# A change to a kernel

A Trainium2 kernel in raw Bass. Each change is traced through the code before it is run; then its result is given, and at the end why.

## The inputs

From the reference program:

~~~python
D_MODEL = 1024
BATCH = 1
SEQ = 1024
DEPTH = 2
GRID_W = 64
EPS = 1e-6
A_HEADS = 8
A_HEAD_DIM = D_MODEL // 16
A_WIDTH = A_HEADS * A_HEAD_DIM
CONV_WIDTH = 3
B_GROUPS = 4
B_GROUP_DIM = D_MODEL // 8
B_WIDTH = B_GROUPS * B_GROUP_DIM
EVEN_IN = 4 * A_WIDTH + 2 * B_WIDTH
EVEN_MIX = A_WIDTH + B_WIDTH
HEAD_DIM = 128
N_HEADS = D_MODEL // HEAD_DIM
N_KV_HEADS = N_HEADS // 4
Q_WIDTH = N_HEADS * HEAD_DIM
KV_WIDTH = N_KV_HEADS * HEAD_DIM
ODD_IN = 2 * Q_WIDTH + 2 * KV_WIDTH
ROPE_THETA = 10000.0
Q_BLOCK = 128
N_EVEN = (DEPTH + 1) // 2
N_ODD = DEPTH // 2
DEPTH_2 = 1
D_MIX = 2 * D_MODEL
D_POOL = D_MIX // 2
D_MLSTM = D_MIX - D_POOL
POOL_WINDOWS = (2, 4, 8, 16)
N_POOL_GROUPS = len(POOL_WINDOWS)
POOL_GROUP_DIM = D_POOL // N_POOL_GROUPS
N_HEADS_2 = 4
HEAD_DIM_2 = D_MLSTM // N_HEADS_2
QKV_BLOCK = 4
N_QKV_BLOCKS = D_MLSTM // QKV_BLOCK
CONV_WIDTH_2 = 5
CHUNK = 128
N_DIRS = 2
NEG_INF = -1e30
_drawn_inputs = setup_inputs
def setup_inputs(seed=0):
    out = dict(first_inputs(seed))
    for name, value in second_inputs(seed + 1).items():
        if name != "x":
            out[name + "_2"] = value
    return out
def setup_inputs(seed=0):
    import zlib
    import numpy as np
    out = dict(_drawn_inputs(seed))
    spreads = {}
    factors = {'norm_odd': 8.0, 'q_gain': 8.0, 'k_gain': 8.0, 'conv_b_2': 4.996}
    for name, (base, spread) in spreads.items():
        noise = np.random.default_rng([zlib.crc32(name.encode()), seed]).standard_normal(out[name].shape)
        drawn = base * np.exp(spread * noise) if base else spread * noise
        out[name] = __import__('jax').numpy.asarray(drawn.astype(out[name].dtype))
    for name, factor in factors.items():
        out[name] = (out[name] * factor).astype(out[name].dtype)
    return out
~~~

## The kernel

This version passes the check below. Parts that the changes do not touch are left out, as marked.

~~~python
from contextlib import ExitStack
import numpy as np
import concourse.bass as bass
from concourse import mybir
P = 128
S = 1024
D = 1024
KT = D // P
HALF = 512
EPS = 1e-6
F32 = mybir.dt.float32
F32R = mybir.dt.float32r
# ... lines 13 to 17 left out
HEADS, KV_HEADS = 8, 2
GROUP = HEADS // KV_HEADS
QT = S // P
# ... lines 21 to 46 left out
    def link(instruction, semaphore=None):
        semaphore = step if semaphore is None else semaphore
        instruction.then_inc(semaphore, 1)
        count[id(semaphore)] = count.get(id(semaphore), 0) + 1
        eng.wait_ge(semaphore, count[id(semaphore)])
# ... lines 52 to 55 left out
def build(nc, x_t, weight_units, channel_params, ident_in, dft_d, dft_s, rope, edge, block_mask,
          qkv_blocks, gate_w, gate_b, pool_w, reset_mask, out):
    ctx = ExitStack()
    with ctx:
        def sem(name):
            return ctx.enter_context(nc.semaphore(name))
# ... lines 62 to 67 left out
        y2_dram = dram("y2_dram", [KT, P, S])
        y3_dram = dram("y3_dram", [2 * KT, P, S])
        mz_dram = dram("mz_dram", [KT, P, S])
        gate_dram = dram("gate_dram", [16, S])
        bm_dram = dram("bm_dram", [2 * MH, S])
        gr_dram = dram("gr_dram", [2 * MH, S])
        decay_dram = dram("decay_dram", [2 * MH, CH])
        at = [-(-nc.sbuf_base // 32) * 32]
        def keep(name, shape, dt=F32):
            tensor = nc.alloc_sbuf_tensor_at(name, shape, dt, offset=at[0])
            size = 4
            for n in shape[1:]:
                size *= n
            at[0] += -(-size // 32) * 32
            assert at[0] <= nc.sbuf_usable_end, name
# ... lines 83 to 89 stand in the diff
        gain2 = keep("gain2", [P, KT])
        gain_both = keep("gain_both", [P, KT])
        w_raw = keep("w_raw", [P, 3, KT * P])
        w_hi = keep("w_hi", [P, 2, KT * P], F32R)
        w_lo = keep("w_lo", [P, 2, KT * P], F32R)
        def col(name, i=0):
            return par[:, PARAMS[name] + i:PARAMS[name] + i + 1]
        op_start = at[0]
        op_hi = keep("op_hi", [P, KT, S], F32R)
        op_lo = keep("op_lo", [P, KT, S], F32R)
        phase_start = at[0]
        opb_hi = keep("opb_hi", [P, KT, S], F32R)
        opb_lo = keep("opb_lo", [P, KT, S], F32R)
        opb_raw = nc.alloc_sbuf_tensor_at("opb_raw", [P, KT, S], F32, offset=phase_start + 4 * S * KT)
        rest_start = at[0]
# ... lines 105 to 108 left out
        assert at[0] <= rstd_start
        rstd_a = nc.alloc_sbuf_tensor_at("rstd_a", [P, S], F32, offset=rstd_start)
        at[0] = phase_start
# ... lines 112 to 123 left out
        assert at[0] <= rest_start
        y1_in = [stage_y[:, 0, :], stage_y[:, 1, :], stage_y[:, 2, :],
                 sq_a[:, 0, :], sq_a[:, 1, :], acc_a[:, :], y_a[:, 0, :], y_a[:, 1, :]]
        at[0] = op_start
        pt_b_lo = nc.alloc_sbuf_tensor_at("pt_b_lo", [P, QT, 2 * P], F32R, offset=at[0])
        v_all = keep("v_all", [P, KV_HEADS, 2, QT, P], F32R)
        v_hi, v_lo = v_all[:, :, 0, :, :], v_all[:, :, 1, :, :]
        pt_hi = keep("pt_hi", [P, QT, 2 * P], F32R)
        pt_lo = keep("pt_lo", [P, QT, 2 * P], F32R)
        prob = keep("prob", [P, 2, S])
        rope_sb = keep("rope_sb", [P, 2, S])
        sz_q = keep("sz_q", [P, 2, S])
        y_b = keep("y_b", [P, 2, S])
        assert at[0] <= phase_start
        at[0] = rest_start
        q_hi = keep("q_hi", [P, 2, S], F32R)
        q_lo = keep("q_lo", [P, 2, S], F32R)
        pt_b_hi = nc.alloc_sbuf_tensor_at("pt_b_hi", [P, QT, 2 * P], F32R, offset=at[0])
# ... lines 142 to 150 stand in the diff
        sq_c = keep("sq_c", [P, 2, S])
        acc_c = keep("acc_c", [P, S])
        acc_g = keep("acc_g", [P, S])
        gw_eff = keep("gw_eff", [P, 2 * KT, 16])
        edge_sb = keep("edge_sb", [P, 4, 2, PAD])
        gb_sb = keep("gb_sb", [16, 1])
        rstd_c, rstd_g = acc_c, acc_g
        at[0] = op_start + 4 * S * (2 * KT - 4)
        bdt = keep("bdt", [P, 3 * KT, P])
        gw_sb = keep("gw_sb", [P, 3 * KT, 16])
        blocks_d = keep("blocks_d", [P, 3, KT, 4])
        bmask_d = keep("bmask_d", [P, 32])
        assert at[0] <= phase_start
        at[0] = phase_start
        u_rows = keep("u_rows", [P, KT, S + 4])
# ... lines 166 to 170 left out
        y_d_start = at[0]
# ... lines 172 to 174 left out
        at[0] = op_start
# ... lines 176 to 181 left out
        assert at[0] <= op_start + 4 * S * (2 * KT - 2)
        at[0] = op_start + 4 * S * (2 * KT - 2)
        mz_sb = keep("mz_sb", [P, 2, S])
        assert at[0] <= phase_start
        h_tok = [nc.alloc_sbuf_tensor_at(f"h_tok{h}", [P, CH, MD], F32, offset=phase_start + 8 * h * S)
                 for h in range(MH)]
        at[0] = phase_start + 4 * KT * (2 * S + 4)
        cq = nc.alloc_sbuf_tensor_at("cq", [P, 2, NDIR, 2, P], F32, offset=at[0] + 4 * KT * P)
# ... lines 190 to 200 left out
        rows_start = at[0]
        i_row = keep("i_row", [36, S])
        f_row = keep("f_row", [36, S])
        assert at[0] <= y_d_start
        at[0] = phase_start + 4 * KT * (2 * S + 4)
        b_row = keep("b_row", [36, S])
        a_row = keep("a_row", [36, S])
        at[0] = y_d_start + 4 * 2 * S
# ... lines 209 to 214 left out
        at[0] = rows_start
        g_rows = keep("g_rows", [32, S])
        at[0] = rows_start
        v_tok = keep("v_tok", [P, 2, CH, VE])
        at[0] += 4 * NDIR * MD
        assert at[0] >= max(phase_start + 4 * S * 3 * KT, y_d_start + 4 * 2 * S)
        bm_b = keep("bm_b", [P, NDIR, S])
        out_e = keep("out_e", [P, 2, S])
        at[0] = op_start
        o_hi = keep("o_hi", [P, 2 * KT, S], F32R)
        assert at[0] == phase_start
        xf = keep("xf", [P, KT, S])
        out_last = nc.alloc_sbuf_tensor_at("out_last", [P, 2, S], F32, offset=at[0] + 4 * S * (2 * KT - 2))
# ... lines 228 to 246 left out
        x_done = sem("x_done")
        half_done = sem("half_done")
        sq_ready, stat_done, rstd_ready = sem("sq_ready"), sem("stat_done"), sem("rstd_ready")
        acc_ready = sem("acc_ready")
        r_stored, r_loaded = sem("r_stored"), sem("r_loaded")
        hi_ready, op_ready = sem("hi_ready"), sem("op_ready")
        x_stored = sem("x_stored")
        y_in = [sem(f"y_in{i}") for i in range(KT)]
        y_made = sem("y_made")
        y_stored = [sem(f"y_stored{i}") for i in range(2)]
        dve_step, act_step = sem("dve_step"), sem("act_step")
        bu_ready, parts_ready, fft1_done = sem("bu_ready"), sem("parts_ready"), sem("fft1_done")
        spec_ready, fft2_done = sem("spec_ready"), sem("fft2_done")
        ax_ready, prod_done, szb_ready, sza_ready = sem("ax_ready"), sem("prod_done"), sem("szb_ready"), sem("sza_ready")
        zb_scaled, za_scaled = sem("zb_scaled"), sem("za_scaled")
# ... lines 262 to 267 stand in the diff
        szq_ready, s_done, neg_ready, exp_done = sem("szq_ready"), sem("s_done"), sem("neg_ready"), sem("exp_done")
        p_ready, t_done, pt_hi_ready, pt_ready = sem("p_ready"), sem("t_done"), sem("pt_hi_ready"), sem("pt_ready")
        pv_done, yq_done = sem("pv_done"), sem("yq_done")
        consts_d = sem("consts_d")
        bdt_ready, weff_done, weff_ready = sem("bdt_ready"), sem("weff_done"), sem("weff_ready")
        u_ready, conv_done, c_ready, gate_done, gate_ready, gate_stored = (
            sem("u_ready"), sem("conv_done"), sem("c_ready"), sem("gate_done"), sem("gate_ready"), sem("gate_stored"))
        pooled_ready, mix_done, szp_ready = sem("pooled_ready"), sem("mix_done"), sem("szp_ready")
        zp_scaled, mz_scaled = sem("zp_scaled"), sem("mz_scaled")
        pw_loaded = [sem(f"pw_loaded{i}") for i in range(2)]
        mz_ready = sem("mz_ready")
        mz_stored = [sem(f"mz_stored{i}") for i in range(2)]
        consts_e, rows_in = sem("consts_e"), sem("rows_in")
        rows_clear, bm_made, row_act, row_dve = sem("rows_clear"), sem("bm_made"), sem("row_act"), sem("row_dve")
        g_made, g_moved, decay_in = sem("g_made"), sem("g_moved"), sem("decay_in")
# ... lines 283 to 309 left out
            before = {"y1": 0, "y2": int(k < THROUGH["y1"]),
                      "y3": int(k % KT < THROUGH["y1"]) + int(k % KT < THROUGH["y2"])}[layer]
            return 16 * (before + k // KT + 1)
        def out_buffer(h):
            return out_e if h < LAST else out_last
        def side_bank(h, n):
            if h >= 1:
                return pair[1][:, 0:HALF]
            return (pair[1][:, 0:HALF], pair[1][:, HALF:S], aux[:, 0:HALF], aux[:, HALF:S],
                    pair[0][:, 0:HALF], pair[0][:, HALF:S])[n]
        def bank(job):
            return (job + (job >= BASE[5])) % 2
        def space(job):
            return aux[:, 0:S] if job == BASE[5] + 2 else pair[bank(job)][:, :]
        def updates(d):
            return pair[1][:, :] if d else aux[:, S:2 * S]
        DEFERRED = 4 * (HEADS - 1) - 1
        DEEP = QT * (HEADS - 1)
        def weights_of(m):
            return (pt_b_hi, pt_b_lo) if m > DEFERRED and m % 2 == 0 else (pt_hi, pt_lo)
        PREP = 6
        FIRST_PREP = (0, 1, 2, 4, 5, 3)
        def prep_bank(h, n):
            if h >= 1 or n in (0, 2):
                return aux[:, 0:S]
            return pair[0][:, :] if n == 5 else aux[:, S:2 * S]
        PREP_FROM = 1
        SCORES_AT = {7: (0, 8)}
        WEIGH_AT = (7, 8)
        LAST = MH - 1
        DECAY_AT = [{3: (0, 4), 4: (4, 8), 5: (8, 11), 6: (11, 14), 7: (14, 16)}] + \
            [{1: (0, 4), 2: (4, 8), 3: (8, 12), 6: (12, 16)}] * LAST
        SPREAD = {(0, 1): (0, 1), (0, 2): (2, 3, 4), (0, 3): (5, 6, 7)}
        OWN = {(1, 9): (4,), (1, 10): (3,), (1, 12): (2,), (1, 13): (5,), (1, 15): (1, 6), (0, 1): (0,), (0, 2): (7,)}
        AT_END = {(1, 9): (4,), (1, 10): (3,), (1, 12): (5,)}
        STATS_AT = [SPREAD] * (LAST - 1) + [OWN, AT_END]
# ... lines 346 to 359 left out
        def _(sp):
# ... lines 361 to 406 left out
            for h in range(HEADS):
                weights_to(min(BASE[2] + 11 + 2 * h, BASE[3] + 3))
                store_y("y2", h, y_b)
                if h == HEADS - 2:
# ... lines 411 to 413 left out
                    sp.wait_ge(s_done, QT * HEADS)
# ... lines 415 to 460 left out
            for t in range(KT):
# ... lines 462 to 464 left out
                if t == ROWS_AT:
# ... lines 466 to 471 left out
                    for d in range(NDIR):
                        for n, row in enumerate((a_row, t_row, f_row, b_row)):
# ... lines 474 to 493 left out
            def load_rows(h, half):
                if h >= 1:
                    sp.wait_ge(cq_ready, NDIR * ((CH - 1) * (h - 1) + (CH // 2 - 1 if half == 0 else CH - 1)))
                for d in range(NDIR):
                    cols = slice(0, HALF) if half == d else slice(HALF, S)
# ... lines 499 to 548 left out
            for half in range(2):
                cols = slice(half * HALF, (half + 1) * HALF)
# ... lines 551 to 556 left out
        def _(pool):
            def split(u):
# ... lines 559 to 564 left out
                pool.tensor_tensor(w_lo[:, u % 2, :], w_raw[:, u % 3, :], w_hi[:, u % 2, :],
                                   ALU.subtract).then_inc(w_split, 1)
            def split_begin(u):
# ... lines 568 to 570 left out
                pool.tensor_tensor(w_lo[:, u, 0:HALF], w_raw[:, u, 0:HALF], w_hi[:, u, 0:HALF],
                                   ALU.subtract).then_inc(w_half, 1)
            def split_rest(u):
# ... lines 574 to 576 left out
                pool.tensor_tensor(w_lo[:, u, HALF:S], w_raw[:, u, HALF:S], w_hi[:, u, HALF:S],
                                   ALU.subtract).then_inc(w_split, 1)
# ... lines 579 to 593 left out
            def scaled(h, n, d):
                c = n if d == 0 else CH - 1 - n
                cols = slice(c * P, (c + 1) * P)
# ... lines 597 to 619 left out
        def _(pe):
            def unit(u, job, hi, lo, layer, kt0=0, wait_operand=False, first=True, last=True, slots=None, read=None, between=None):
# ... lines 622 to 627 left out
                for k in range(KT):
                    if wait_operand:
                        pe.wait_ge(op_ready, OP0[layer] + kt0 + k + 1)
                    mm = unit_tile(u, job, hi, lo, k, kt0, first, last, slots)
# ... lines 632 to 636 left out
            def unit_tile(u, job, hi, lo, k, kt0=0, first=True, last=True, slots=None):
# ... lines 638 to 641 left out
                for n, (w, x, kx) in enumerate(((wh, hi, khi), (wh, lo, kt0 + k), (wl, hi, khi))):
                    for half in range(2):
                        cols = slice(half * HALF, (half + 1) * HALF)
# ... lines 645 to 648 left out
            def high_products(u, k, hi, slot, acc=None, first=True):
                acc = pair[bank(u)] if acc is None else acc
                for w in (w_hi, w_lo):
                    for half in range(2):
                        cols = slice(half * HALF, (half + 1) * HALF)
                        pe.matmul(acc[:, cols], w[:, u % 2, k * P:(k + 1) * P], hi[:, slot, cols],
                                  start=(first and k == 0 and w is w_hi), stop=False)
            def low_products(u, k, lo, last, acc=None, kt0=0):
                acc = pair[bank(u)] if acc is None else acc
                for half in range(2):
                    cols = slice(half * HALF, (half + 1) * HALF)
                    mm = pe.matmul(acc[:, cols], w_hi[:, u % 2, k * P:(k + 1) * P], lo[:, kt0 + k, cols],
                                   start=False, stop=(last and k == KT - 1))
                return mm
            def first_pair(u, layer, hi, lo, slots=tuple(range(KT)), last=True, free=None, between=None, begun=0,
# ... lines 664 to 666 left out
                for k in range(begun, KT):
                    pe.wait_ge(hi_ready, OP0[layer] + k + 1)
                    high_products(u, k, hi, slots[k], acc)
# ... lines 670 to 673 left out
                for k in range(ahead):
                    high_products(u + 1, k, hi, slots[k])
                for k in range(KT):
                    pe.wait_ge(op_ready, OP0[layer] + k + 1)
                    mm = low_products(u, k, lo, last, acc)
# ... lines 679 to 681 left out
                for k in range(ahead, KT):
                    high_products(u + 1, k, hi, slots[k])
                for k in range(KT):
                    mm = low_products(u + 1, k, lo, last)
                mm.then_inc(unit_done, 1)
            def norm_stats(n, acc, o):
                pe.wait_ge(acc_ready, (KT - 1) * (n + 1))
                for half in range(2):
                    cols = slice(half * HALF, (half + 1) * HALF)
                    mm = pe.matmul(o[:, cols], ones[:, :], acc[:, cols], start=True, stop=True)
                mm.then_inc(stat_done, 1)
            def half_products(u, job, half, hi, lo, kt0, first, last, between=None):
                cols = slice(half * HALF, (half + 1) * HALF)
                for k in range(KT):
# ... lines 696 to 698 left out
                    for n, (w, x) in enumerate(((wh, hi[:, slot, cols]), (wh, lo[:, kt0 + k, cols]),
                                                (wl, hi[:, slot, cols]))):
# ... lines 701 to 705 left out
            def half_stats(half, acc, last, o):
                cols = slice(half * HALF, (half + 1) * HALF)
                pe.matmul(o[:, cols], ones[:, :], acc[:, cols], start=True, stop=False)
                pe.wait_ge(sq_ready, KT * 4 + half)
                pe.matmul(o[:, cols], ones[:, :], last[:, cols], start=False, stop=True).then_inc(stat_done, 1)
            def last_pair(u, job, hi, lo):
                pe.wait_ge(w_split, u + 1)
                pe.wait_ge(pair_free[bank(job)], job // 2)
                half_products(u, job, 0, hi, lo, 0, True, False)
                pe.wait_ge(w_split, u + 2)
                half_products(u + 1, job, 0, hi, lo, KT, False, True).then_inc(half_done, 1)
# ... lines 717 to 719 left out
                half_products(u, job, 1, hi, lo, 0, True, False, between=first_stats)
                half_products(u + 1, job, 1, hi, lo, KT, False, True).then_inc(half_done, 1)
# ... lines 722 to 725 left out
            for half in range(2):
                cols = slice(half * HALF, (half + 1) * HALF)
# ... lines 728 to 731 left out
                for n, (w, x) in enumerate(((w_hi, op_hi), (w_hi, op_lo), (w_lo, op_hi))):
# ... lines 733 to 784 left out
            def v_transpose(g):
# ... lines 786 to 788 left out
                for t in range(QT):
# ... lines 790 to 794 left out
            for g in range(KV_HEADS):
# ... lines 796 to 805 left out
                for half in range(2):
                    cols = slice(half * HALF, (half + 1) * HALF)
                    mm = pe.matmul(aux[:, cols], ones[:, :], sq_b[:, cols], start=True, stop=True)
                mm.then_inc(qstat, 1)
            v_transpose(KV_HEADS - 1)
            def piece(h, which, c, quarters):
                u = BASE[2] + 4 + 2 * h + which
                cols = slice(c * HALF, (c + 1) * HALF)
                bank = side_bank(h, 4 * which + c)
                if quarters[0] == 0:
                    pe.wait_ge(w_split, u + 1)
                    if h == 1 and which == 0 and c == 0:
                        pe.wait_ge(q_scaled, KV_HEADS + 1)
                    elif h >= 1:
                        pe.wait_ge(bg_free, 6 * h + 4 * which + c)
                for k in range(2 * quarters[0], 2 * quarters[-1] + 2):
                    wh = w_hi[:, u % 2, k * P:(k + 1) * P]
                    wl = w_lo[:, u % 2, k * P:(k + 1) * P]
                    for n, (w, x) in enumerate(((wh, opb_hi), (wh, opb_lo), (wl, opb_hi))):
                        mm = pe.matmul(bank, w, x[:, k, cols], start=(k == 0 and n == 0),
                                       stop=(k == KT - 1 and n == 2))
                if quarters[-1] == 3:
                    mm.then_inc(bg_done if c == 0 else unit_done, 1)
            def q_stats(h, c):
                pe.wait_ge(qsq, KV_HEADS + 2 * h + c + 1)
                if h >= 1:
# ... lines 832 to 839 stand in the diff
                    pe.wait_ge(qhi_ready, KV_HEADS + h + 1)
                    pe.wait_ge(v_ready, KV_HEADS)
                if t >= 2:
                    pe.wait_ge(exp_done, t - 1)
                b = (t % 2) * S
                g = h // GROUP
                rows = slice(i * P, (i + 1) * P)
                for n, (a, k) in enumerate(((q_hi, k_hi), (q_hi, k_lo), (q_lo, k_hi))):
                    if i == 0 and n == 2:
                        pe.wait_ge(q_ready, KV_HEADS + h + 1)
                    for half in range(2):
                        cols = slice(half * HALF, (half + 1) * HALF)
                        mm = pe.matmul(aux[:, b + half * HALF:b + (half + 1) * HALF],
                                       a[:, h % 2, rows], k[:, g, cols],
                                       start=(n == 0), stop=(n == 2))
                mm.then_inc(s_done, 1)
            def turn(t):
                pe.wait_ge(p_ready, t + 1)
                if t >= 1:
                    pe.wait_ge(pt_ready, t)
                else:
                    pe.wait_ge(bg_free, 6)
                for k in range(QT):
                    mm = pe.transpose(pair[0][:, k * P:(k + 1) * P],
                                      prob[:, t % 2, k * P:(k + 1) * P], ident[:, :])
                mm.then_inc(t_done, 1)
            def weigh_half(m, half):
# ... lines 867 to 872 left out
                for k in range(half * QT // 2, (half + 1) * QT // 2):
                    for n, (v, p) in enumerate(((v_hi, p_hi), (v_hi, p_lo), (v_lo, p_hi))):
                        mm = pe.matmul(pair[1][:, HALF:HALF + 2 * P], v[:, g, k, :], p[:, k, :],
                                       start=(k == 0 and n == 0), stop=(k == QT - 1 and n == 2))
# ... lines 877 to 890 left out
            def beside(t):
                h, i = t // QT, t % QT
# ... lines 893 to 896 left out
                if i == 0:
                    piece(h + 1, 0, 0, (0, 1, 2, 3) if h >= 1 else (2, 3))
                if i == 1:
                    piece(h + 1, 0, 1, (0,))
                if i == 2:
                    piece(h + 1, 0, 1, (1, 2, 3))
                if i == 3:
                    q_stats(h + 1, 0)
                if i >= 4 and h + 1 == HEADS - 1:
                    if i in (4, 6):
                        piece(h + 1, 1, 0, (i - 4, i - 3))
                    if i == 7:
                        piece(h + 1, 1, 1, (0, 1))
                elif i >= 4:
                    piece(h + 1, 1, (i - 4) // 2, (3,) if i % 2 else (0, 1, 2))
            for t in range(QT * HEADS):
                h, i = t // QT, t % QT
                if i == 4 and h + 1 < HEADS:
                    q_stats(h + 1, 1)
                turn(t)
                if i == 6:
                    beside(t)
                if t <= DEEP:
                    scores(t + 2)
                elif t + 3 < QT * HEADS:
                    scores(t + 3)
                if t // 2 > DEFERRED:
                    weigh_half(t // 2 - 1, t % 2)
                if i != 6:
                    beside(t)
                if t == DEEP:
                    scores(t + 3)
                if h == HEADS - 1 and i >= QT - 3:
                    if i == QT - 3:
                        pe.wait_ge(w_split, BASE[3] + 1)
                        pe.wait_ge(exp_done, QT * HEADS - 1)
                    for k in {QT - 3: (0, 1), QT - 2: (2,), QT - 1: (3, 4)}[i]:
# ... lines 934 to 942 left out
            pe.wait_ge(pt_ready, QT * HEADS)
# ... lines 944 to 956 left out
            def gates(t):
                for half in range(2):
                    cols = slice(half * HALF, (half + 1) * HALF)
# ... lines 960 to 976 left out
            for g in range(4):
                for i in range(4):
# ... lines 979 to 981 left out
                    if i >= 2:
# ... lines 983 to 987 left out
                        for half in range(2):
                            cols = slice(half * HALF, (half + 1) * HALF)
# ... lines 990 to 1009 left out
            def prepare(h, n):
# ... lines 1011 to 1023 left out
                if n < 2:
                    for half in range(2):
                        cols = slice(half * HALF, (half + 1) * HALF)
# ... lines 1027 to 1122 left out
            for n, (e, i) in enumerate(Y3_UNITS):
# ... lines 1124 to 1137 left out
        def _(act):
# ... lines 1139 to 1148 left out
            def gained(k, x, gain, hi):
                link(act.activation(hi[:, k, :], x[:, k, :], ACT.Copy, scale=col(gain, k)), hi_ready)
# ... lines 1151 to 1159 left out
            def y_hi(layer, k, src, hi, slot=None):
# ... lines 1161 to 1168 left out
                link(act.activation(hi[:, k if slot is None else slot, :], src, ACT.Copy), hi_ready)
# ... lines 1170 to 1172 left out
            link(act.activation(ln_ahead[:, :], eps_col[:, :], ACT.Copy))
            act.wait_ge(par_in, 16)
            act.wait_ge(x_first, 16)
            link(act.activation(op_hi[:, 0, 0:HALF], xa[:, 0, 0:HALF], ACT.Copy, scale=col("norm_even", 0)), x_half_hi)
            act.wait_ge(x_loaded[0], 16)
            link(act.activation(op_hi[:, 0, HALF:S], xa[:, 0, HALF:S], ACT.Copy, scale=col("norm_even", 0)), hi_ready)
# ... lines 1179 to 1184 left out
            for j in range(AB):
# ... lines 1186 to 1189 left out
                link(act.activation(bu[:, :, :].rearrange("p a b -> p (a b)"), pair[u % 2][:, :],
                                     ACT.Copy), bu_ready)
# ... lines 1192 to 1195 left out
                link(act.activation(ax_sb[:, :], pair[(u + 1) % 2][:, :], ACT.Copy), ax_ready)
# ... lines 1197 to 1204 left out
                link(act.activation(full[:, 0:HALF_SET], sets[:, 0:HALF_SET], ACT.Copy))
                for k1 in range(HALF_SET, RADIX):
                    link(act.activation(full[:, k1, :, 1:P], sets[:, RADIX - k1, :, P - 1:0:-1], ACT.Copy))
                link(act.activation(full[:, HALF_SET:RADIX, :, 0], sets[:, RADIX - HALF_SET:0:-1, :, 0], ACT.Copy),
# ... lines 1209 to 1227 left out
            def raw_square(c, cols):
                act.wait_ge(q_scaled, c + 1)
                link(act.activation(sq_b[:, cols], q_raw[:, 0, cols], ACT.Square), qsq)
            def raw_swap(cols):
                half = P // 2
                link(act.activation(q_raw[0:half, 1, cols], q_raw[half:P, 0, cols], ACT.Copy))
                link(act.activation(q_raw[half:P, 1, cols], q_raw[0:half, 0, cols], ACT.Copy))
# ... lines 1235 to 1239 left out
            def split_hi(r, dst, cols):
                act.wait_ge(qr_ready, r + 1)
                link(act.activation(dst, q_raw[:, 0, cols], ACT.Copy), qhi_ready)
            whole = slice(0, S)
            for g in range(KV_HEADS):
                raw_square(g, whole)
                raw_swap(whole)
                act.wait_ge(qstat, g + 1)
                head_ln(aux[:, 0:S], whole)
                head_rstd()
                split_hi(g, k_hi[:, g, :], whole)
                act.wait_ge(vtr_done, g + 1)
                link(act.activation(v_hi[:, g, :, :].rearrange("p a b -> p (a b)"),
                                     aux[:, 2 * HALF:4 * HALF], ACT.Copy), vhi_ready)
            def columns(c):
# ... lines 1255 to 1260 stand in the diff
                act.wait_ge(qstat, KV_HEADS + 2 * h + c + 1)
                link(act.activation(rstd_b[:, columns(c)], side_bank(h, 2 + c), ACT.Copy))
                signal(bg_free)
            def q_hi_head(h):
                if h >= 2:
                    act.wait_ge(s_done, QT * (h - 1))
                split_hi(KV_HEADS + h, q_hi[:, h % 2, :], whole)
            def gate_silu(h):
                act.wait_ge(z_scaled, 2 * h + 2)
                link(act.activation(sz_q[:, h % 2, :], sz_q[:, h % 2, :], ACT.Silu), szq_ready)
            def exponentials(t):
                act.wait_ge(neg_ready, t + 1)
                if t >= 2:
                    act.wait_ge(t_done, t - 1)
# ... lines 1275 to 1277 left out
            def turned(t):
                act.wait_ge(t_done, t + 1)
                m = t // 2
                if m >= 1:
                    act.wait_ge(pv_done, m if m <= DEFERRED else m - 1)
                link(act.activation(weights_of(m)[0][:, :, (t % 2) * P:(t % 2 + 1) * P],
                                     pair[0][:, :].rearrange("p (k q) -> p k q", k=QT),
                                     ACT.Copy), pt_hi_ready)
            for c in range(2):
                q_square_half(0, c)
                q_swap_half(0, c)
            for c in range(2):
                q_sums(0, c)
            head_ln(rstd_b[:, :], whole)
            head_rstd()
            q_hi_head(0)
            exponentials(0)
            for t in range(QT * HEADS):
                h, i = t // QT, t % QT
                beside = h + 1 < HEADS
                if beside and i == 4:
                    q_sums(h + 1, 1)
                turned(t)
                if t <= DEEP:
                    exponentials(t + 1)
                if DEEP <= t < QT * HEADS - 2:
                    exponentials(t + 2)
                if beside and i == 1:
                    q_square_half(h + 1, 0)
                    q_swap_half(h + 1, 0)
                if i == 1:
                    gate_silu(h)
                if beside and i == 3:
                    q_square_half(h + 1, 1)
                    q_sums(h + 1, 0)
                    q_swap_half(h + 1, 1)
                if beside and i == 4:
                    head_ln(rstd_b[:, :], whole)
                if beside and i == 5:
                    head_rstd()
                    q_hi_head(h + 1)
                if not beside and i >= 3:
                    y_hi("y2", i - 3, opb_raw[:, i - 3, :], opb_hi)
            for k in range(QT - 3, KT - 1):
                y_hi("y2", k, opb_raw[:, k, :], opb_hi)
            y_hi("y2", KT - 1, y_b[:, (KT - 1) % 2, :], opb_hi)
            for k in range(KT):
                act.wait_ge(x_done, KT + k + 1)
                link(act.activation(op_hi[:, k, :], xc[:, k, :], ACT.Copy, scale=gain_both[:, k:k + 1]), hi_ready)
# ... lines 1327 to 1350 left out
            def log_sigmoid():
# ... lines 1352 to 1355 left out
                link(act.activation(t_row[:, :], t_row[:, :], ACT.Ln, bias=ones[0:36, 0:1]), row_act)
            def gate_factors():
                d0, d1 = slice(0, MH), slice(32, 32 + MH)
# ... lines 1359 to 1369 left out
            def take(h, n):
# ... lines 1371 to 1376 left out
                chunks = slice(4 * (n % 2), 4 * (n % 2) + 4)
# ... lines 1378 to 1385 left out
                link(act.activation(dst, src, ACT.Copy), prep_act)
            def weigh_keys(h, m):
# ... lines 1388 to 1393 left out
                link(act.activation(k_w[:, ks // 2 % 2, d, :], k_tok[:, h % 2, c, :], ACT.Copy, scale=g_tok[:, c, r:r + 1]),
                     kw_ready)
            def decayed(h, q):
# ... lines 1397 to 1402 left out
                cols = slice(c * P, (c + 1) * P)
# ... lines 1404 to 1427 left out
            def out_skip(h, i):
# ... lines 1429 to 1434 left out
                link(act.activation(out_buffer(h)[:, i, :], c_rows[:, n, :], ACT.Copy, scale=col("skip", n)),
# ... lines 1436 to 1438 left out
            def sum_copy(h, m):
# ... lines 1440 to 1444 left out
                link(act.activation(num_a[:, n % 2, d, :], pair[0][:, d * HALF:d * HALF + VE],
                                     ACT.Copy), acp_ready)
# ... lines 1447 to 1487 left out
            for half in range(2):
                cols = slice(half * HALF, (half + 1) * HALF)
# ... lines 1490 to 1497 left out
        def _(dve):
            link, signal = linker(dve, dve_step)
            def low_part(lo, full, hi, done):
                link(dve.tensor_tensor(lo, full, hi, ALU.subtract), done)
            def gained_low(k, x, gain, op0, hi, lo):
                dve.wait_ge(hi_ready, op0 + k + 1)
                link(dve.scalar_tensor_tensor(out=lo[:, k, :], in0=x[:, k, :], scalar=gain,
                                              in1=hi[:, k, :], op0=ALU.mult, op1=ALU.subtract), op_ready)
            def low(k, full, op0, hi=None, lo=None):
                dve.wait_ge(hi_ready, op0 + k + 1)
                low_part((op_lo if lo is None else lo)[:, k, :], full,
                         (op_hi if hi is None else hi)[:, k, :], op_ready)
            def accumulate(n, k, sq, acc, weighted=None):
                dve.wait_ge(sq_ready, KT * n + k + 1)
                if weighted is not None:
                    if k == 0:
                        link(dve.tensor_scalar(weighted[:, :], acc[:, :], gain2[:, 0:1], None, ALU.mult))
                    else:
                        link(dve.scalar_tensor_tensor(out=weighted[:, :], in0=sq[:, k % 2, :],
                                                      scalar=gain2[:, k:k + 1], in1=weighted[:, :],
                                                      op0=ALU.mult, op1=ALU.add))
                if k >= 1:
                    link(dve.tensor_tensor(acc[:, :], acc[:, :], sq[:, k % 2, :], ALU.add), acc_ready)
            def free(unit_no):
                signal(pair_free[unit_no % 2])
            link(dve.memset(ones[:, :], 1.0), ready0)
            link(dve.memset(eps_col[:, :], EPS), ready0)
            link(dve.memset(eps2_col[:, :], EPS * EPS), ready0)
            link(dve.memset(u_pad[:, 0:1], 0.0))
            link(dve.memset(u_pad[:, S + 1:S + 2], 0.0))
            dve.wait_ge(par_in, 16)
            for half, (made, done) in enumerate(((x_half_hi, x_half_op), (hi_ready, op_ready))):
                cols = slice(half * HALF, (half + 1) * HALF)
                dve.wait_ge(made, 1)
                link(dve.scalar_tensor_tensor(out=op_lo[:, 0, cols], in0=xa[:, 0, cols], scalar=col("norm_even", 0),
                                              in1=op_hi[:, 0, cols], op0=ALU.mult, op1=ALU.subtract), done)
            gained_low(1, xa, col("norm_even", 1), 0, op_hi, op_lo)
            for k in range(KT):
                if k + 2 < KT:
                    gained_low(k + 2, xa, col("norm_even", k + 2), 0, op_hi, op_lo)
                accumulate(0, k, sq_a, acc_a)
            final = par[:, PARAMS["final_norm"]:PARAMS["final_norm"] + KT]
            link(dve.tensor_tensor(gain2[:, :], final, final, ALU.mult))
            link(dve.tensor_scalar(gain2[:, :], gain2[:, :], EPS, None, ALU.add))
            link(dve.tensor_tensor(gain_both[:, :], final,
# ... lines 1543 to 1547 left out
            for j in range(AB):
# ... lines 1549 to 1552 left out
                link(dve.tensor_tensor(fold[:, 4:8, :], bu[:, 0:4, :], bu[:, 4:8, :], ALU.subtract))
# ... lines 1554 to 1556 left out
                link(dve.tensor_tensor(parts[:, 4:6, :], fold[:, 0:2, :], fold[:, 2:4, :], ALU.subtract))
                link(dve.tensor_tensor(bu[:, 2, :], fold[:, 5, :], fold[:, 7, :], ALU.subtract))
                link(dve.tensor_tensor(bu[:, 3, :], fold[:, 5, :], fold[:, 7, :], ALU.add))
                link(dve.tensor_tensor(parts[:, 0, :], bu[:, 0, :], bu[:, 1, :], ALU.add))
                link(dve.tensor_tensor(parts[:, 1, :], bu[:, 0, :], bu[:, 1, :], ALU.subtract))
# ... lines 1562 to 1566 left out
                combine(parts[:, 7, :], bu[:, 3, :], R2, fold[:, 6, :], ALU.subtract, parts_ready)
# ... lines 1568 to 1634 left out
            def split_lo(r, lo, hi, cols):
                dve.wait_ge(qhi_ready, r + 1)
                low_part(lo, q_raw[:, 0, cols], hi, q_ready)
            whole = slice(0, S)
            for g in range(KV_HEADS):
                u = BASE[2] + 2 * g
                wait_job(dve, u)
                by_token(q_raw[:, 0, :], pair[u % 2][:, :])
                signal(q_scaled)
                free(u)
                rotate(g, "k_gain", whole)
                u = BASE[2] + 2 * g + 1
                wait_job(dve, u)
                by_token(prob[:, g, :], pair[u % 2][:, :])
                signal(vt_ready)
                free(u)
                scale_head(g)
                split_lo(g, k_lo[:, g, :], k_hi[:, g, :], whole)
                dve.wait_ge(vhi_ready, g + 1)
                low_part(v_lo[:, g, :, :].rearrange("p a b -> p (a b)"), aux[:, 2 * HALF:4 * HALF],
                         v_hi[:, g, :, :].rearrange("p a b -> p (a b)"), v_ready)
            def q_rotate_half(h, c):
                rotate(KV_HEADS + 2 * h + c, "q_gain", slice(c * HALF, (c + 1) * HALF))
            def head_columns(c):
                return slice(c * HALF, (c + 1) * HALF)
            def q_token_half(h, c):
                u = BASE[2] + 4 + 2 * h
                if c == 0:
                    dve.wait_ge(bg_done, 2 * h + 1)
                else:
                    dve.wait_ge(unit_done, u + 1)
                cols = head_columns(c)
                link(dve.tensor_tensor(q_raw[:, 0, cols], side_bank(h, c), rstd_a[:, cols], ALU.mult), q_scaled)
                signal(bg_free)
                if c == 1:
                    signal(pair_free[u % 2])
            def z_token_half(h, c):
                u = BASE[2] + 5 + 2 * h
                if c == 0:
# ... lines 1674 to 1676 left out
                cols = head_columns(c)
                link(dve.tensor_tensor(sz_q[:, h % 2, cols], side_bank(h, 4 + c), rstd_a[:, cols], ALU.mult),
# ... lines 1679 to 1682 left out
            def q_lo_head(h):
                split_lo(KV_HEADS + h, q_lo[:, h % 2, :], q_hi[:, h % 2, :], whole)
            def maxima(t):
                dve.wait_ge(s_done, t + 1)
# ... lines 1687 to 1696 left out
            def turned_low(t):
                dve.wait_ge(pt_hi_ready, t + 1)
                cols = slice((t % 2) * P, (t % 2 + 1) * P)
                p_hi, p_lo = weights_of(t // 2)
                low_part(p_lo[:, :, cols], pair[0][:, :].rearrange("p (k q) -> p k q", k=QT),
                         p_hi[:, :, cols], pt_ready)
            def gate_values(n):
# ... lines 1704 to 1709 left out
                cols = slice(m * 2 * P, (m + 1) * 2 * P)
# ... lines 1711 to 1715 left out
                q_token_half(0, c)
            for c in range(2):
                q_rotate_half(0, c)
            scale_head(KV_HEADS)
            q_lo_head(0)
            for c in range(2):
                z_token_half(0, c)
            maxima(0)
            maxima(1)
            normalise(0)
            for t in range(QT * HEADS):
                h, i = t // QT, t % QT
                beside = h + 1 < HEADS
                if beside and i in (1, 3):
# ... lines 1730 to 1735 stand in the diff
                    z_token_half(HEADS - 1, 1)
                turned_low(t)
                if beside and h + 1 < HEADS - 1 and i == 5:
                    z_token_half(h + 1, 0)
                if t <= DEEP:
                    normalise(t + 1)
                elif t + 2 < QT * HEADS:
                    normalise(t + 2)
                if beside and i == 5:
                    scale_head(KV_HEADS + h + 1)
                if t <= DEEP:
                    maxima(t + 2)
                if t == DEEP:
                    normalise(t + 2)
                if DEEP <= t < QT * HEADS - 3:
                    maxima(t + 3)
                if beside and i == 5:
                    q_lo_head(h + 1)
                m = t // 2 - 1
                if m >= 0 and t % 2 == (0 if m < DEFERRED else 1):
                    gate_values(m)
                if beside and i in (3, 4):
                    q_rotate_half(h + 1, i - 3)
            gate_values(4 * HEADS - 1)
            for k in range(KT - 1):
                low(k, opb_raw[:, k, :], OP0["y2"], opb_hi, opb_lo)
            low(KT - 1, y_b[:, (KT - 1) % 2, :], OP0["y2"], opb_hi, opb_lo)
            def block_diagonal(dst, blocks, mask, done=None):
                link(dve.tensor_tensor(dst.rearrange("p (m o) -> p m o", o=4),
# ... lines 1765 to 1804 left out
            for g, w in enumerate(WINDOWS):
                left = (w - 1) // 2
                right = w - 1 - left
                for i in range(2):
# ... lines 1809 to 1823 left out
                    link(dve.scalar_tensor_tensor(out=pooled[:, i, :], in0=total, scalar=1.0 / w,
                                           in1=pool_pad[:, PAD:PAD + S], op0=ALU.mult,
                                           op1=ALU.subtract), pooled_ready)
# ... lines 1827 to 1840 left out
            d0, d1 = slice(0, MH), slice(32, 32 + MH)
# ... lines 1842 to 1850 left out
            link(dve.scalar_tensor_tensor(out=f_row[:, :], in0=f_row[:, :], scalar=0.0, in1=t_row[:, :],
                                        op0=ALU.min, op1=ALU.subtract))
# ... lines 1853 to 1859 left out
            link(dve.tensor_tensor(f_row[:, :], b_row[:, :], t_row[:, :], ALU.subtract))
            link(dve.tensor_tensor(i_row[:, :], i_row[:, :], b_row[:, :], ALU.subtract))
# ... lines 1862 to 1924 left out
            def denominators(h, n):
                dve.wait_ge(acp_ready, sums_before(h, n, NDIR))
                den = num_a[:, n % 2, :, MD]
                part = small[:, n % 2, :, :]
                link(dve.scalar_tensor_tensor(out=part[:, 0, :], in0=den, scalar=-1.0, in1=e_pair[:, h, n, :],
                                              op0=ALU.mult, op1=ALU.max))
                link(dve.tensor_tensor(part[:, 0, :], part[:, 0, :], den, ALU.max))
                link(dve.reciprocal(part[:, 1, :], part[:, 0, :]))
# ... lines 1933 to 2030 left out
            def last_sum(half):
                cols = slice(half * HALF, (half + 1) * HALF)
# ... lines 2033 to 2035 left out
            def final(half, k):
                cols = slice(half * HALF, (half + 1) * HALF)
# ... lines 2038 to 2049 left out
def _tables():
# ... lines 2051 to 2067 left out
    edge = np.ones((4, 2, PAD))
    for g, w in enumerate(WINDOWS):
# ... lines 2070 to 2077 left out
    reset = np.ones((36, S))
# ... lines 2079 to 2082 left out
def _units(w, blocks):
    out = []
    for b in blocks:
        cols, k0 = b if isinstance(b, tuple) else (b, 0)
        part = w[k0 * P:(k0 + KT) * P][:, cols]
        out.append(part.reshape(KT, P, P).transpose(1, 0, 2).reshape(P, KT * P))
    return out
def kernel(**inputs):
# ... lines 2091 to 2127 left out
    turned = qkv.transpose(0, 1, 2, 4, 3).reshape(3, KT, P, 4).transpose(2, 0, 1, 3)
    gw = a["w_gates_2"][0].reshape(NDIR, 3 * KT, P, 2, MH).transpose(2, 1, 3, 0, 4).reshape(P, 3 * KT, 16)
    gb = a["b_gates_2"][0].reshape(NDIR, 2, MH).transpose(1, 0, 2).reshape(16, 1)
    arrays = {"x_t": a["x"][0].T.reshape(KT, P, S), "weight_units": np.stack(units),
              "channel_params": np.concatenate([params[k] for k in PARAMS], 1),
              "qkv_blocks": np.stack([straight, turned]), "gate_w": gw, "gate_b": gb,
# ... lines 2134 to 2143 left out
~~~

## The check

Each version is built for the chip and then run in the instruction-level simulator with its race detector on. The run must end, and the outputs must be finite and agree with the reference within bounds. A version can fail by a data race, a semaphore race, a deadlock, NaN or inf, wrong values, a read of memory that it has not written, or a refusal by the build. The simulator fills memory that was never written with NaN and refuses most reads of bytes that still belong to an earlier tile.

## Change 1, to the kernel above

~~~diff
--- before.py
+++ after.py
@@ -83,7 +83,9 @@
             return tensor
         par = keep("par", [P, N_PARAMS])
         ident = keep("ident", [P, P])
+        ones_start = at[0]
         ones = keep("ones", [P, P])
+        ones_r = nc.alloc_sbuf_tensor_at("ones_r", [P, P], F32R, offset=ones_start)
         eps_col = keep("eps_col", [P, 1])
         eps2_col = keep("eps2_col", [P, 1])
         ln_ahead = keep("ln_ahead", [P, 1])
@@ -142,9 +144,12 @@
         k_all = keep("k_all", [P, KV_HEADS, 2, S], F32R)
         k_hi, k_lo = k_all[:, :, 0, :], k_all[:, :, 1, :]
         q_raw = keep("q_raw", [P, 2, S])
+        sq_start = at[0]
         sq_b = keep("sq_b", [P, S])
+        sq_lo = nc.alloc_sbuf_tensor_at("sq_lo", [P, HALF], F32R, offset=sq_start)
         rstd_b = sq_b
         stat_b = keep("stat_b", [P, 2, 4])
+        sq_hi = keep("sq_hi", [P, HALF], F32R)
         assert at[0] <= rstd_start
         at[0] = rest_start
         xc = keep("xc", [P, KT, S])
@@ -262,6 +267,7 @@
         qsq, qstat, qrstd, qr_ready = sem("qsq"), sem("qstat"), sem("qrstd"), sem("qr_ready")
         q_scaled, z_scaled = sem("q_scaled"), sem("z_scaled")
         raw_ready = sem("raw_ready")
+        sq_hi_made, sq_lo_made = sem("sq_hi_made"), sem("sq_lo_made")
         qhi_ready, q_ready = sem("qhi_ready"), sem("q_ready")
         bg_done, bg_free = sem("bg_done"), sem("bg_free")
         vt_ready, vtr_done, vhi_ready, v_ready = sem("vt_ready"), sem("vtr_done"), sem("vhi_ready"), sem("v_ready")
@@ -832,8 +838,13 @@
                     pe.wait_ge(bg_free, 6 * h + 2 + c)
                 else:
                     pe.wait_ge(qrstd, KV_HEADS)
-                pe.matmul(side_bank(h, 2 + c), ones[:, :], sq_b[:, c * HALF:(c + 1) * HALF],
-                          start=True, stop=True).then_inc(qstat, 1)
+                if c == 0 and h >= 1:
+                    pe.wait_ge(sq_lo_made, h)
+                    pe.matmul(side_bank(h, 2), ones_r[:, :], sq_hi[:, :], start=True, stop=False)
+                    pe.matmul(side_bank(h, 2), ones_r[:, :], sq_lo[:, :], start=False, stop=True).then_inc(qstat, 1)
+                else:
+                    pe.matmul(side_bank(h, 2 + c), ones[:, :], sq_b[:, c * HALF:(c + 1) * HALF],
+                              start=True, stop=True).then_inc(qstat, 1)
             def scores(t):
                 h, i = t // QT, t % QT
                 if i == 0:
@@ -1255,6 +1266,8 @@
                 return slice(c * HALF, (c + 1) * HALF)
             def q_square_half(h, c):
                 raw_square(KV_HEADS + 2 * h + c, columns(c))
+                if c == 0 and h >= 1:
+                    link(act.activation(sq_hi[:, :], sq_b[:, columns(0)], ACT.Copy), sq_hi_made)
             def q_swap_half(h, c):
                 raw_swap(columns(c))
             def q_sums(h, c):
@@ -1730,6 +1743,9 @@
                     q_token_half(h + 1, i // 2)
                 if beside and h >= 1 and i == 0:
                     z_token_half(h, 1)
+                if beside and i == 2:
+                    dve.wait_ge(sq_hi_made, h + 1)
+                    link(dve.tensor_tensor(sq_lo[:, :], sq_b[:, 0:HALF], sq_hi[:, :], ALU.subtract), sq_lo_made)
                 if t == DEEP - 1:
                     z_token_half(HEADS - 1, 0)
                 if t == DEEP + 1:
~~~

### Trace

1. Hunks in order.
 - `ones_r`: F32R [P, P] view at `ones_start`, the bytes of `ones`.
 - `sq_lo`: F32R [P, 512] view over the first 2 KiB of `sq_b`. `sq_hi`: new F32R [P, 512], 2048 bytes, after `stat_b`.
 - Semaphores `sq_hi_made`, `sq_lo_made`.
 - PE `q_stats`: for c == 0 and h >= 1, a wait on `sq_lo_made` and two matmuls into `side_bank(h, 2)`.
 - ACT `q_square_half`: for c == 0 and h >= 1, a copy `sq_b` to `sq_hi`.
 - DVE main loop: at i == 2 a wait on `sq_hi_made`, then `sq_lo = sq_b - sq_hi`.

2. `ones_r`. The bytes are written by `link(dve.memset(ones[:, :], 1.0), ready0)` under the name `ones`, type F32; nothing writes under `ones_r`. Its first read is in `q_stats(1, 0)`. At that point PE has waited on `sq_lo_made` >= 1, a DVE increment issued long after the memset, whose own completion `link` awaited. So the bytes are written and ordered. The value 1.0 is a power of two, so a reduced-mantissa reading of it is still 1.0. Could the builder object to an F32R stationary operand written as F32? The Trainium skill does not say, and no printed line tests it; it stays an unsettled risk.

3. Space. From `rest_start`: `q_hi` 8192, `q_lo` 8192, `k_all` 16384, `q_raw` 8192, `sq_b` 4096, `stat_b` 32, now `sq_hi` 2048. The sum is 47136 bytes, before it 45088. The bound is `assert at[0] <= rstd_start`, and the line that sets `rstd_start` is left out, as is N_PARAMS.
 A rough total is possible: `ident` and `ones` 1024, three eps columns 96, two gains 64, weights 12288 + 8192 + 8192, operands 65536 + 65536, giving 160928 plus `par` and the base. With about 208 KiB usable per partition, as the Trainium skill's SBUF page gives, 212992 - 160928 - 47136 leaves 4928 bytes. If `rstd_a` (4096 bytes) sat at the very end, 832 bytes would remain for `par` and the base. That is room for about 200 parameter columns at base 0. Tight, but the printed lines do not show an overflow.

4. Counts on `sq_hi_made`. `q_square_half(0, c)` before the loop fails `h >= 1`, so it adds none. In the loop the call is `q_square_half(h + 1, 0)` under `beside and i == 1`.
 - t = 1: argument 1, count becomes 1. DVE at t = 2 waits for h + 1 = 1.
 - t = 25: argument 4, count 4. DVE at t = 26 waits for 4.
 - t = 49: argument 7, count 7. DVE at t = 50 waits for 7.
 At t = 57 `beside` is false on both sides. The `link` helper's own wait uses the same per-semaphore count, kept per engine; only ACT increments this semaphore, so it agrees.

5. Counts on `sq_lo_made`. DVE makes it 1 at t = 2, 4 at t = 26 and 7 at t = 50. PE calls `q_stats(h + 1, 0)` at i == 3, where the parameter is the head itself: at t = 3 it waits for 1, at t = 27 for 4, at t = 51 for 7. The numbers match, and each threshold is met by one increment only.

6. Does the new DVE wait make a cycle? At t = 2 DVE blocks before `turned_low(2)`. ACT must reach the copy in its iteration t = 1: `turned(1)`, `exponentials(2)`, then `raw_square` for head 1.
 - `turned(1)` needs `t_done` >= 2, so `turn(1)` on PE, which needs `p_ready` >= 2 (`normalise(1)`, DVE t = 0) and `pt_ready` >= 1 (`turned_low(0)`). Both precede the block.
 - `exponentials(2)` needs `neg_ready` >= 3, produced by `maxima(2)` at DVE t = 0, and `t_done` >= 1.
 - `raw_square` needs `q_scaled` from `q_token_half(h + 1, i // 2)` at DVE i == 1, before the block. That one needs `bg_done`, from `piece(h + 1, 0, 0, ...)` at PE i == 0.
 - `gate_silu(h)` comes after the copy on ACT, so it holds nothing up.
 The same offsets hold at t = 26 and t = 50, since `t <= DEEP` (56) there. In those trips `turned(25)` also waits `pv_done` >= 12; the PE lines issuing that weigh are left out, but the wait is old and concerns earlier tiles whose `turned_low` has run.
 PE at i == 3 then waits for DVE at i == 2. DVE at i == 2 depends on ACT i == 1, not on PE i == 3. The order is acyclic.

7. In-place subtraction. Could `sq_lo` overwrite squares still needed? Readers of `sq_b[:, 0:HALF]` for heads >= 1 are now the ACT copy and the DVE subtract alone, because the F32 matmul survives for c == 1 (columns 512 to 1023) and for head 0. The copy is finished when `sq_hi_made` arrives. The subtract reads and writes the same 4-byte elements at the same addresses; two SBUF tensor inputs leave no 2-port mode, so no half-split order appears. All three operands start at partition 0.

8. Later writers of these bytes. `q_sums(h + 1, 0)` writes `rstd_b[:, 0:512]`, the bytes of `sq_lo`, after `act.wait_ge(qstat, KV_HEADS + 2 * h + c + 1)`. That increment is on the second matmul, and matmuls complete in program order, so both reads are over.
 `sq_hi` is next written one head later by ACT, which has passed that `qstat` wait. The DVE read of `sq_hi` precedes it through `sq_lo_made`, PE and `qstat`.
 The next `raw_square` into `sq_b` must follow DVE's `scale_head` read of `rstd_b`: its `q_scaled` wait is met by `q_token_half` at DVE i == 1 of the following head, after `scale_head` at i == 5.

9. PSUM. For h >= 1 `side_bank(h, 2)` is `pair[1][:, 0:HALF]`, one 2 KiB bank. The matmuls are start=True, stop=False, then start=False, stop=True, with nothing between them. `weigh_half` uses `pair[1][:, HALF:HALF + 2 * P]`, another bank, so its start clears nothing here. The earlier contents are released by `pe.wait_ge(bg_free, 6 * h + 2 + c)`, kept ahead of both. Each matmul is F32R against F32R with 512 columns.

10. Values. `sq_hi` is the rounded square and `sq_lo` the rounded remainder; multiplied by 1.0 and added in fp32 they recover the square nearly to fp32. `qstat` still gains one per call, so its thresholds are unchanged.

11. Reuse of `sq_hi`'s bytes. In the next phase `acc_g` covers offsets 45056 to 49152 from `rest_start`, over `sq_hi` at 45088. The last `sq_hi` read is at t = 51, and ACT consumed its `qstat` long before `y_hi("y2", ...)`. Earlier tenants, if any, would sit on left-out lines; the first `sq_hi` write comes only at head 1.

12. Weighing. No counted wait, bank or overwrite fails. Left over are the left-out `rstd_start` (a build refusal if space runs out) and the F32R reading of `ones`. The riskiest access is the in-place `sq_lo` write over `sq_b`, closed by `dve.wait_ge(sq_hi_made, h + 1)` and the `qstat` wait. The forecast is that the version passes, with a build refusal as the main alternative.

Verdict before the run: it passes the check (chance of passing: 66 in 100).

### Result

The version read memory that it had not written, or went out of bounds.

~~~text
RuntimeError: Attempt to read data for sbuf tensor ones_r_52 (id: 9) accessed memory that's potentially conflicting with
  - ones_51 (line 77, 
~~~

## Trying a fix

Trace step 2 judged the bytes written and ordered but missed whose they are: the message refuses `ones_r_52` (id 9) because `ones_51` (line 77, the rest is cut) overlaps it. Only `ones` was written there. A repair can write under each name before its reads; a separate tile needs unproven space.

~~~diff
--- before.py
+++ after.py
@@ -1268,4 +1268,5 @@
                 raw_square(KV_HEADS + 2 * h + c, columns(c))
                 if c == 0 and h >= 1:
+                    link(act.activation(ones_r[:, :], ones[:, :], ACT.Copy))
                     link(act.activation(sq_hi[:, :], sq_b[:, columns(0)], ACT.Copy), sq_hi_made)
             def q_swap_half(h, c):
@@ -1274,4 +1275,6 @@
                 act.wait_ge(qstat, KV_HEADS + 2 * h + c + 1)
                 link(act.activation(rstd_b[:, columns(c)], side_bank(h, 2 + c), ACT.Copy))
+                if c == 0 and h >= 1:
+                    link(act.activation(ones[:, :], ones_r[:, :], ACT.Copy))
                 signal(bg_free)
             def q_hi_head(h):
~~~

Each head writes `ones_r` before `sq_hi_made`, so PE sees it through `sq_lo_made`. ACT writes `ones` back after the `qstat` wait and before the `bg_free` signal that `q_stats(h, 1)` awaits as 6 * h + 3. The earlier `q_sums` waits end all older PE reads, and no byte is added. A reader of `ones` on a left-out line between the copies, or a refusal of the in-place copy, would break this. Both look less likely than a pass. Chance of passing: 77 in 100.

The patched version passed the check.

The run confirms that the writes under each name satisfy the check; it was not run on a chip. The patch only quiets the check: both copies move 1.0 onto its own bytes, so the values stay the same. It adds two ACT copies for each head that takes the split. "Each head writes `ones_r`" is false for head 0: `h >= 1` leaves heads 1 to 7. Neither hunk was run alone.

## Why change 1 failed

The rule that decides the case is the stated check's: most reads are refused where the bytes still belong to another tensor, whatever they hold. Before the change these bytes had one name, under which the memset wrote and the reads were made.

Only the checker objects. An operand on the chip is a start address and steps, by the Trainium skill's SBUF page, and a linked memset had written 1.0 there, ordered before the read through `sq_lo_made`.

The trace in hindsight. Step 2 went wrong. It found the deciding fact, "nothing writes under `ones_r`", then moved to "So the bytes are written and ordered". It assumed that written bytes suffice under any name, and left only a dtype objection open. The stated check, which "refuses most reads of bytes that still belong to an earlier tile", pointed to the refusal before the run.

Step 12 carried the miss on: it ranked space and a build refusal as the main alternative and called the `sq_lo` write the riskiest access.

Step 7 treated `sq_lo` over `sq_b` by order alone. The ownership rule holds there too: PE reads `sq_lo` after a write under that name, and `rstd_b[:, columns(c)]` rewrites the bytes as `sq_b` before `head_ln` reads them. The patched version ran through those lines and passed.

The sums 160928, 47136 and 4928 and the semaphore counts recount correctly. The failing run reached a read, so the space assertion held, and the patched version adds no bytes.

To carry over. When a change adds a second tensor name over bytes already allocated, find a write under the new name before its first read, and one under the old name before that name is read again; a correct value and a correct order under the other name do not satisfy this check.
